# A change to a kernel

A Trainium2 kernel in raw Bass. Each change is traced through the code before it is run; then its result is given, and at the end why.

## The inputs

From the reference program:

~~~python
D_MODEL = 1024
BATCH = 1
SEQ = 256
DEPTH = 2
N_BRANCH = 4
HEAD_DIM = 64
BRANCH_WIDTH = D_MODEL // N_BRANCH
N_HEADS = BRANCH_WIDTH // HEAD_DIM
NORM_EPS = 1e-6
RW_DECAY_LORA = 64
RW_AAA_LORA = 64
RW_GATE_LORA = 128
RW_DECAY_SCALE = 0.606531
RW_LN_EPS = 64e-5
SB_BLOCK = 128
RET_CHUNK = 128
RET_GN_EPS = 1e-5
ROPE_BASE = 10000.0
CONV_WIDTH = 31
CONV_LN_EPS = 1e-5
D_FF = 2816
N_EXPERTS = 8
TOP_K = 2
D_FF_EXPERT = 1408
MOE_BLOCK = 256
RW_IN = 3 * BRANCH_WIDTH + RW_DECAY_LORA + RW_AAA_LORA + RW_GATE_LORA
SB_IN = 3 * BRANCH_WIDTH
RET_IN = 4 * BRANCH_WIDTH
CONV_IN = 2 * BRANCH_WIDTH
N_IN = RW_IN + SB_IN + RET_IN + CONV_IN
MIX_SPLITS = [RW_IN, RW_IN + SB_IN, RW_IN + SB_IN + RET_IN]
RW_SPLITS = [BRANCH_WIDTH, 2 * BRANCH_WIDTH, 3 * BRANCH_WIDTH,
             3 * BRANCH_WIDTH + RW_DECAY_LORA, 3 * BRANCH_WIDTH + RW_DECAY_LORA + RW_AAA_LORA]
DEPTH_2 = 1
N_HEADS_2 = 8
N_KV_GROUPS = 2
GROUP_SIZE = N_HEADS_2 // N_KV_GROUPS
CMP_STRIDE = 16
def setup_inputs(seed=0):
    out = dict(first_inputs(seed))
    for name, value in second_inputs(seed + 1).items():
        if name != "x":
            out[name + "_2"] = value
    return out
def setup_inputs(seed=0):
    import zlib
    import numpy as np
    out = dict(_drawn_inputs(seed))
    spreads = {}
    factors = {'rw_w2': 3.013,
     'rw_k_k': 15.136,
     'rw_ln_b': 8.0,
     'sb_q_norm': 3.072,
     'sb_k_norm': 2.737,
     'conv_b': 7.087,
     'conv_ln_b': 8.0,
     'q_norm_gain_2': 8.0,
     'k_norm_gain_2': 8.0,
     'cmp_b1_2': 8.0,
     'lru_ba_2': 64.0,
     'lru_bx_2': 45.236,
     'rel_bias_2': 5.845}
    for name, (base, spread) in spreads.items():
        noise = np.random.default_rng([zlib.crc32(name.encode()), seed]).standard_normal(out[name].shape)
        drawn = base * np.exp(spread * noise) if base else spread * noise
        out[name] = __import__('jax').numpy.asarray(drawn.astype(out[name].dtype))
    for name, factor in factors.items():
        out[name] = (out[name] * factor).astype(out[name].dtype)
    return out
~~~

## The kernel

This version passes the check below. Parts that the changes do not touch are left out, as marked.

~~~python
import concourse.bass as bass
import numpy as np
from concourse import mybir
F32 = mybir.dt.float32
U32 = mybir.dt.uint32
I32 = mybir.dt.int32
F32R = mybir.dt.float32r
ALU = mybir.AluOpType
ACT = mybir.ActivationFunctionType
AX = mybir.AxisListType
P = 128
T = 256
# ... lines 13 to 16 left out
RING = 11
HIS = 3
HD = 64
CH = 32
NCH = T // CH
# ... lines 22 to 25 left out
TAPS = 31
# ... lines 27 to 45 left out
PCOL = {}
# ... lines 47 to 55 left out
QCOL = {}
# ... lines 57 to 71 left out
EPS_COL = {"norm": 0, "sbq": 1, "rwln": 2, "gn": 3, "one": 4}
# ... lines 73 to 101 left out
    before = (same & (i[:, None] < i[None, :])).astype(np.float32)
    upto = (same & (i[:, None] <= i[None, :])).astype(np.float32)
# ... lines 104 to 106 left out
    put("eps", np.tile(np.array([NORM_EPS, NORM_EPS * HD, RW_LN_EPS, GN_EPS, 1.0, 0, 0, 0], np.float32), (P, 1)))
# ... lines 108 to 119 left out
    def done(self, engine, name=None, by=1):
        self.count[engine] += by
        if name:
            assert (self.section, name) not in self.steps, name
            self.steps[self.section, name] = (engine, self.count[engine])
        return self.sem[engine], by
    def after(self, name, section=None):
        engine, n = self.known[section or self.section, name] if self.known is not None else ("pe", 1)
        return self.sem[engine], n
def program(nc, dram, known):
    plan = Plan(nc, known)
    after, done = plan.after, plan.done
    blk_in = [nc.alloc_semaphore(f"block_in_slot{s}") for s in range(RING)]
    blk_used = nc.alloc_semaphore("blocks_used")
    sb = lambda name, *dims: nc.alloc_sbuf_tensor(name, [P, int(np.prod(dims))], F32)[:, :]
# ... lines 135 to 149 left out
    banks = {n: nc.alloc_psum_tensor(f"bank_{n}", [P, 512], F32)[:, :] for n in ("P0", "P1", "Z0", "Z1", "O", "C", "Y", "X")}
# ... lines 151 to 153 left out
    C = lambda name, i=0, n=None: col(cst, CCOL, name, i, n)
    eps = lambda name: C("eps", EPS_COL[name], 1)
# ... lines 156 to 204 left out
    cut.at = at
# ... lines 206 to 208 left out
    cut.at[0] = start + a * n
# ... lines 210 to 213 left out
    pe.matmul(out, hi, x_hi, start=start, stop=False, skip_group_check=True)
    pe.matmul(out, hi, x_lo, start=False, stop=False, skip_group_check=True)
    return pe.matmul(out, lo, x_hi, start=False, stop=stop, skip_group_check=True)
def load_blocks(env, sp, first, last):
    for n in range(first, last):
        if n >= RING:
            sp.wait_ge(env["blk_used"], n - RING + 1)
        sp.dma_start(env["ring"][:, n % RING, :], env["dram"]["stream"][n]).then_inc(env["blk_in"][n % RING], 16)
class Blocks:
# ... lines 223 to 225 left out
    def next(self):
        slot, r = (self.first + self.n) % RING, (self.first + self.n) // RING
        self.pe.wait_ge(self.env["blk_in"][slot], (r + 1) * 16)
        self.n += 1
        return self.env["ring"][:, slot, :]
    def col(self):
        return self.next().rearrange("p (k n) -> p k n", k=KD)
    def split(self, k=KD):
        slot, part = (self.first + self.n) % RING, self.splits % len(self.slots)
# ... lines 235 to 237 left out
        return (self.slots[part].rearrange("p (k n) -> p k n", k=k),
                self.env["ring_lo"][:, slot, :].rearrange("p (k n) -> p k n", k=k))
# ... lines 240 to 246 left out
class HiParts:
# ... lines 248 to 250 left out
        self.done = env["sem"]("blocks_hi_parts_written", section)
    def upto(self, count):
        env, a = self.env, self.a
        for i in range(self.n, min(count, len(self.blocks))):
            n = self.first + self.blocks[i]
            slot = n % RING
            a.wait_ge(env["blk_in"][slot], (n // RING + 1) * 16)
            if i >= len(self.slots):
                a.wait_ge(env["blk_used"], self.first + self.blocks[i - len(self.slots)] + 1)
            elif self.first:
                a.wait_ge(env["blk_used"], self.first)
            a.activation(self.slots[i % len(self.slots)], env["ring"][:, slot, :], ACT.Copy)\
             .then_inc(self.done, 1)
            self.n = i + 1
class LoParts:
# ... lines 266 to 269 left out
        self.done = env["sem"]("blocks_lo_parts_written", section)
    def upto(self, count):
        env, v = self.env, self.v
        for i in range(self.n, min(count, len(self.blocks))):
            slot = (self.first + self.blocks[i]) % RING
            v.wait_ge(self.hi_done, i + 1)
# ... lines 276 to 282 stand in the diff
    after, done, ident, C = env["after"], env["done"], env["ident"], env["C"]
    cut = carver(env)
    cut.at[0] = SPARE_AT
# ... lines 286 to 308 left out
def mix_section(env, layer):
    nc, dram, x, banks, h_hi, h_lo = (env[n] for n in ("nc", "dram", "x", "banks", "h_hi", "h_lo"))
    after, done, C, eps, ident, col, plan = (env[n] for n in ("after", "done", "C", "eps", "ident", "col", "plan"))
    first = MIX1_AT if layer else 0
    P0, P1, Z0, Z1, BO, BC, BY, BX = (banks[n] for n in ("P0", "P1", "Z0", "Z1", "O", "C", "Y", "X"))
    pair = lambda b: b.rearrange("p (j t) -> p j t", j=2)
    quad = lambda b: b.rearrange("p (j t) -> p j t", j=4)
    cut = carver(env)
    prm = env["params"][:, layer]
    R = lambda name, i=0, n=1: col(prm, PCOL, name, i, n)
# ... lines 319 to 321 left out
    KR = cut(2, NCH, 2, P)
    BK = cut(2, 2, NCH, P)
# ... lines 324 to 327 left out
    MT = cut(2, 4, P)
# ... lines 329 to 331 left out
    yT = MT[:, 0].rearrange("p a n -> p (a n)").rearrange("p (j t) -> p j t", j=2)
    cut.at[0] = region_at
# ... lines 334 to 337 left out
    cut.at[0] = max(cut.at[0], region_end)
# ... lines 339 to 343 left out
    rg, acc, scr = (cut(2, T) for _ in range(3))
# ... lines 345 to 348 left out
    assert cut.at[0] <= SPARE_AT, cut.at[0]
    cut.at[0] = SPARE_AT
    sbqn, sbkn = cut(2, T), cut(2, T)
# ... lines 352 to 358 stand in the diff
    mview = merged.rearrange("p k t -> p (k t)")
    rq, rkk, rqr, rkr = (mview[:, i * 512:(i + 1) * 512].rearrange("p (j t) -> p j t", j=2) for i in range(4))
    sqx = merged
# ... lines 362 to 368 left out
    def gpsimd(g):
# ... lines 370 to 372 left out
        if layer == 0:
            g.memset(KR, 0.0).then_inc(*done("pool"))
        g.memset(BK, 0.0).then_inc(*done("pool"))
        g.memset(u[:, :, 0:PAD], 0.0).then_inc(*done("pool", "zeroed"))
    def tensor(pe):
# ... lines 378 to 389 left out
        def project_values():
            for b in range(4):
                hi, lo = blocks.split(2)
                for i in range(2):
                    k = 2 * b + i
                    for a in range(TT2):
                        s = slice(a * P, (a + 1) * P)
                        mm = three_passes(pe, (P0, P1)[a], h_hi[:, k, s], h_lo[:, k, s], hi[:, i, :], lo[:, i, :],
# ... lines 398 to 403 left out
        for k in range(KD):
# ... lines 405 to 408 left out
            mm = pe.matmul(BX[:, 0:T], C("ones"), sqx[:, k, :], start=(k == 0), stop=(k == KD - 1))
        mm.then_inc(*done("pe", "ssx"))
        bank_of = [P0, P1]
        readers = {}
        def take(bank, reader):
            if bank.tensor.name in readers:
                pe.wait_ge(*after(readers[bank.tensor.name]))
            readers[bank.tensor.name] = reader
# ... lines 417 to 443 left out
        pe.matmul(BX, C("headones"), flat(scr), start=True, stop=True).then_inc(*done("pe", "kk_ss"))
# ... lines 445 to 456 left out
        pe.matmul(BC, C("headones"), flat(scr), start=True, stop=True).then_inc(*done("pe", "rkr_sum"))
# ... lines 458 to 463 left out
        take(BX, "sbq_rms")
        pe.wait_ge(*after("sbq_sq"))
        pe.matmul(BX, C("headones"), flat(sbo), start=True, stop=True).then_inc(*done("pe", "sbq_ss"))
        in_proj("conv_a")
        take(BX, "sbk_rms")
        pe.wait_ge(*after("sbk_sq"))
        pe.matmul(BX, C("headones"), flat(sbo), start=True, stop=True).then_inc(*done("pe", "sbk_ss"))
        in_proj("conv_b")
# ... lines 472 to 486 left out
        def apply(branch, y, ready):
            pe.wait_ge(*after(ready))
            w = [blocks.next(), blocks.next()]
            for q in range(4):
                bank = bank_of[turn[0] % 2]
                turn[0] += 1
                take(bank, f"applied_{branch}_{q}")
                for j in range(2):
                    d = 2 * q + j
                    for c in range(2):
                        mm = pe.matmul(bank[:, j * T:(j + 1) * T], w[c][:, d * P:(d + 1) * P], y[:, c, :],
                                       start=(c == 0), stop=(c == 1))
                        if c == 0:
                            blocks.release(mm)
                mm.then_inc(*done("pe", f"p_{branch}_{q}"))
            blocks.unreleased += 2
        def gram(c):
            z = Z0 if c % 2 == 0 else Z1
# ... lines 505 to 517 stand in the diff
            take(o, f"BK_{c}")
            for w in range(2):
                for j in range(2):
                    mm = pe.transpose(quad(o)[:, 2 * w + j, :], BK[:, w, j, c, :], ident)
# ... lines 522 to 526 left out
        def mt_of(g, k):
            return [G[:, 4 * g + i, 0, :] for i in range(4)] if k == 0 else [MT[:, k % 2, i, :] for i in range(4)]
        def squares(g, k):
# ... lines 530 to 535 left out
            for i in range(4):
                mm = pe.matmul(quad(BC)[:, i, :], mt[i], m[i], start=True, stop=True)
            mm.then_inc(*done("pe", f"p_M_{g}_{k}"))
            if k < 4:
                take(BX, f"MT_{g}_{k}")
                for i in range(4):
                    mm = pe.matmul(quad(BX)[:, i, :], m[i], mt[i], start=True, stop=True)
                mm.then_inc(*done("pe", f"p_MT_{g}_{k}"))
        def inverse(g, k):
# ... lines 545 to 547 left out
            for i in range(4):
                mm = pe.matmul(quad(BY)[:, i, :], M[:, k % 2, i, :], TI[:, 4 * g + i, :], start=True, stop=True)
# ... lines 550 to 585 left out
        take(Z1, "ret_std")
        pe.wait_ge(*after("ret_sq"))
        pe.matmul(Z1, C("headones"), flat(scr), start=True, stop=True).then_inc(*done("pe", "ret_ss"))
# ... lines 589 to 609 stand in the diff
            take(z, f"sb_sp_{hh}")
            pe.matmul(z[:, 0:T], sbk[b:b + HD, j, 0:P], sbq[b:b + HD, j, :], start=True, stop=False,
                      skip_group_check=True)
# ... lines 613 to 623 left out
        def scan_rhs(c):
            take(BC, f"rhs_{c}")
            if c:
                pe.wait_ge(*after(f"S_{c}"))
                for j in range(2):
                    pe.matmul(BC[:, 0:HD], KR[:, j, c, 0, :], S[:, c % 2, j, :], start=(j == 0), stop=False)
# ... lines 630 to 634 left out
        def scan_state(c):
            pe.wait_ge(*after(f"sa_{c}"))
            if c < NCH - 1:
                take(BC, f"S_{c + 1}")
                for j in range(2):
                    o = BC[:, (2 + j) * HD:(3 + j) * HD]
                    pe.matmul(o, BK[:, 0, j, c, :], sa, start=True, stop=False)
                    mm = pe.matmul(o, BK[:, 1, j, c, :], Vst[:, c, :], start=False, stop=True)
                mm.then_inc(*done("pe", f"p_S_{c + 1}"))
            y = BY[:, c * HD:(c + 1) * HD]
            if c:
                for j in range(2):
                    pe.matmul(y, KR[:, j, c, 1, :], S[:, c % 2, j, :], start=(j == 0), stop=False)
# ... lines 648 to 666 left out
        stream = gate_stream()
        def gate_products(count):
            for _ in range(count):
                next(stream)
# ... lines 671 to 675 left out
        for c in range(NCH):
            hh = c // 2
            scan_rhs(c)
# ... lines 679 to 692 stand in the diff
            take(bank, f"yT_{a}")
            pe.wait_ge(*after("yn"))
            for i in range(4):
                mm = pe.transpose(bank[0:HD, i * P:(i + 1) * P], yst[:, 4 * a + i, :], ident)
            mm.then_inc(*done("pe", f"p_yT_{a}"))
        gate_products(16)
        apply("rw", gg, "rw_out")
# ... lines 700 to 718 left out
        for q in range(4):
            pe.wait_ge(*after(f"sqx2_{q}"))
            for j in range(2):
                mm = pe.matmul(Z0[:, 0:T], C("ones"), sqx2[:, 2 * q + j, :], start=(q + j == 0), stop=(q + j == 4))
# ... lines 723 to 725 left out
    def scalar(a):
        def link(ins, name=None):
            ins.then_inc(*done("act", name))
            a.wait_ge(plan.sem["act"], plan.count["act"])
        def act(out, in_, func, name=None, **kw):
            link(a.activation(out, in_, func, **kw), name)
        hi = HiParts(env, a, first, MIX_SPLIT)
        if layer == 0:
            a.wait_ge(env["sem"]("early_constants_in", "load"), 16)
        act(small[:, 16:17], C("ones", 0, 1), ACT.Sqrt)
        for q in range(4):
            a.wait_ge(*(after(f"x_{q}", "dense") if layer else after(f"x_{2 * q + 1}", "load")))
            act(sqx[:, 2 * q:2 * q + 2, :], x[:, 2 * q:2 * q + 2, :], ACT.Square, f"sqx_{q}")
        hi.upto(2)
        a.wait_ge(*after("ssx"))
        act(az[:, 0:T], BX[:, 0:T], ACT.Sqrt, "x_rms", scale=1.0 / D, bias=eps("norm"))
# ... lines 742 to 747 left out
        for q in range(4):
            hi.upto(2 * q + 4)
            a.wait_ge(*after(f"p_rw_raw{q}"))
            act(praw[:, 2 * q:2 * q + 2, 1:T + 1], pair((P0, P1)[q % 2]), ACT.Copy, f"rw_raw{q}")
        hi.upto(10)
        a.wait_ge(*after("kkr"))
        act(scr, kk, ACT.Square, "kk_sq")
        hi.upto(12)
        a.wait_ge(*after("p_sbq_raw"))
        act(sbq, pair(P0), ACT.Copy, "sbq_raw")
        act(sbo, sbq, ACT.Square, "sbq_sq")
        act(pm[0:64, 4, :], pm[0:64, 4, :], ACT.Tanh, "lora_w_in")
        act(pm[:, 5, :], pm[:, 5, :], ACT.Tanh, "lora_g_th", scale=0.5)
        hi.upto(14)
        a.wait_ge(*after("p_sbk_raw"))
        act(sbk, pair(P1), ACT.Copy, "sbk_raw")
        a.wait_ge(*after("w0h"))
        a.wait_ge(*after("lora_w"))
        for j in range(2):
            act(sig[:, j, :], Z0[:, j * T:(j + 1) * T], ACT.Tanh, "thw" if j else None, scale=0.5, bias=w0h[:, j:j + 1])
        a.wait_ge(*after("lora_a"))
        for j in range(2):
            act(av[:, j, :], Z1[:, j * T:(j + 1) * T], ACT.Tanh, "tha" if j else None, scale=0.5,
                bias=w0h[:, 2 + j:3 + j])
        a.wait_ge(*after("kk_ss"))
        act(kn, pair(BX), ACT.Sqrt, "kk_norm")
        hi.upto(15)
        a.wait_ge(*after("cum"))
        act(eP, cumL, ACT.Exp, scale=-RW_SCALE)
        act(eN, cumL, ACT.Exp, scale=RW_SCALE)
        act(eM, prev, ACT.Exp, "decays", scale=-RW_SCALE)
        hi.upto(17)
        for i in range(2):
            a.wait_ge(*after(f"p_values_{i}"))
            act(values[:, :, i, :], pair((P0, P1)[i]), ACT.Copy, f"values_{i}")
        a.wait_ge(*after("lora_g"))
        act(gg, pair(BO), ACT.Copy, "g")
        for i, (name, out, b) in enumerate((("rq_raw", rq, P0), ("rk_raw", rkk, P1), ("rg", rg, P0))):
# ... lines 786 to 788 left out
        act(acc, rg, ACT.Tanh, "rg_th", scale=0.5)
        a.wait_ge(*after("sbq_ss"))
        act(sbqn, pair(BX), ACT.Sqrt, "sbq_rms", bias=eps("sbq"))
        act(sbo, sbk, ACT.Square, "sbk_sq")
        hi.upto(26)
        a.wait_ge(*after("p_conv_a"))
        act(u[:, :, PAD:PAD + T], pair(P1), ACT.Copy, "conv_a")
        a.wait_ge(*after("sbk_ss"))
        act(sbkn, pair(BX), ACT.Sqrt, "sbk_rms", scale=1.0 / HD, bias=eps("norm"))
        hi.upto(28)
        a.wait_ge(*after("p_conv_b"))
# ... lines 800 to 806 stand in the diff
            act(gates[:, slot, d:d + 2, :], pair((P1, P0)[gturn(q) % 2]), ACT.Tanh, f"gate_{q}", scale=0.5)
        gturn = lambda q: q if q < 8 else q + 8
        for c in range(NCH):
            hi.upto(28 + c)
            a.wait_ge(*after(f"p_BK_{c}"))
            act(BK[:, :, :, c, :], quad((BO, BC)[c % 2]).rearrange("p (w j) n -> p w j n", w=2), ACT.Copy, f"BK_{c}")
# ... lines 813 to 815 left out
        def m_copy(g, k):
            a.wait_ge(*after(f"p_M_{g}_{k}"))
            act(M[:, k % 2], quad(BC), ACT.Copy, f"M_{g}_{k}")
# ... lines 819 to 835 left out
        act(scr, rkk, ACT.Square, "ret_sq")
        m_copy(1, 2)
        hi.upto(43)
        a.wait_ge(*after("ret_ss"))
        act(rq, pair(Z1), ACT.Sqrt, "ret_std", scale=1.0 / HD, bias=eps("gn"))
# ... lines 841 to 853 stand in the diff
                hi.upto(44 + 12 * c // 8)
                a.wait_ge(*after(f"sb_z_{hh}"))
                act(exz, (Z0, Z1)[hh % 2][:, 0:384], ACT.Abs)
                act(exz, exz, ACT.Exp, scale=-1.0)
                act(exz, exz, ACT.Ln, f"sb_ln_{hh}", bias=eps("one"))
            if c % 2 == 1:
                hi.upto(44 + (12 * c + 6) // 8)
                a.wait_ge(*after(f"sb_cum_{hh}"))
# ... lines 862 to 869 stand in the diff
        a.wait_ge(*after("sb_o_3"))
        act(sbo, pair(BO), ACT.Copy, "sb_out")
        a.wait_ge(*after("y_var"))
        act(small[:, 8:16], small[:, 0:8], ACT.Sqrt, "y_std", scale=1.0 / HD, bias=eps("rwln"))
        hi.upto(58)
# ... lines 875 to 881 left out
        act(small[:, 16:17], C("ones", 0, 1), ACT.Sqrt)
        for q in range(4):
            hi.upto(62 + 2 * q)
            a.wait_ge(*after(f"x_{q}"))
            act(sqx2[:, 2 * q:2 * q + 2, :], x[:, 2 * q:2 * q + 2, :], ACT.Square, f"sqx2_{q}")
# ... lines 887 to 890 left out
        act(az[:, 0:T], Z0[:, 0:T], ACT.Sqrt, "x2_rms", scale=1.0 / D, bias=eps("norm"))
        h_part("h2_hi", "h2")
    def vector(v):
        def link(ins, name=None):
            ins.then_inc(*done("dve", name))
            v.wait_ge(plan.sem["dve"], plan.count["dve"])
        tt = lambda out, a0, a1, op, name=None: link(v.tensor_tensor(out, a0, a1, op), name)
        ts = lambda out, a0, s1, s2, op0, op1=None, name=None: link(
            v.tensor_scalar(out, a0, s1, s2, op0) if op1 is None else v.tensor_scalar(out, a0, s1, s2, op0, op1), name)
        stt = lambda out, a0, s, a1, op0, op1, name=None: link(
            v.scalar_tensor_tensor(out=out, in0=a0, scalar=s, in1=a1, op0=op0, op1=op1), name)
        MUL, ADD, SUB, MAX = ALU.mult, ALU.add, ALU.subtract, ALU.max
        lo = LoParts(env, v, first, MIX_SPLIT)
        def h_part(name, hi_name, q):
            v.wait_ge(*after(f"{hi_name}_{q}"))
            k = slice(2 * q, 2 * q + 2)
            tt(h_lo[:, k, :], merged[:, k, :], h_hi[:, k, :].bitcast(F32), SUB, f"{name}_{q}")
        def normed(gain, name):
            link(v.reciprocal(az[:, 0:T], az[:, 0:T]))
            for k in range(KD):
                stt(merged[:, k, :], x[:, k, :], R(gain, k), az[:, 0:T], MUL, MUL, f"{name}_{k // 2}" if k % 2 else None)
# ... lines 912 to 918 left out
        ts(w0h, R("w0", 0, 4), 0.5, None, MUL, name="w0h")
        v.wait_ge(*after("praw_zeroed"))
        for q in range(4):
            lo.upto(2 * q + 4)
            v.wait_ge(*after(f"rw_raw{q}"))
            tt(scr, praw[:, 2 * q:2 * q + 2, 0:T], praw[:, 2 * q:2 * q + 2, 1:T + 1], SUB)
            for j in range(2):
                out = vv[:, j, :] if q == 2 else pm[:, 2 * q + j - (2 if q == 3 else 0), :]
                stt(out, scr[:, j, :], R("mu", 2 * q + j), praw[:, 2 * q + j, 1:T + 1], MUL, ADD,
# ... lines 928 to 959 left out
        for hh in range(4):
            lo.upto(18 + hh)
            j, b, c0 = hh // 2, (hh % 2) * HD, hh * CH
            tt(KR[b:b + HD, j, :, 0, c0:c0 + CH], chunks(kk, j, b), chunks(eM, j, b), MUL)
            tt(KR[b:b + HD, j, :, 1, c0:c0 + CH], chunks(pm, j, b), chunks(eP, j, b), MUL)
            tt(BK[b:b + HD, 0, j, :, c0:c0 + CH], chunks(kk, j, b), chunks(av, j, b), MUL)
            tt(BK[b:b + HD, 1, j, :, c0:c0 + CH], chunks(kp, j, b), chunks(eN, j, b), MUL,
# ... lines 967 to 978 left out
        ts(acc, acc, 0.5, 0.5, MUL, ADD)
        tt(rg, rg, acc, MUL, "rg_silu")
        def sb_norm(name, i):
            rms, raw = (sbqn, sbq) if name == "sbq" else (sbkn, sbk)
            if i == 0:
                v.wait_ge(*after(f"{name}_rms"))
            if i < 2:
                link(v.reciprocal(rms[:, i, :], rms[:, i, :]))
            else:
                stt(raw, raw, R("sb_q" if name == "sbq" else "sb_k"), rms, MUL, MUL, f"{name}_n")
        lo.upto(26)
        cos, sin = (C(n).unsqueeze(1).broadcast_to([P, 2, T]) for n in ("cos", "sin"))
        for raw, out, bank, swap, name in ((rq, rqr, BO, "swap_q", "rot_q"), (rkk, rkr, BC, "swap_k", "rot_k")):
            tt(out, raw, cos, MUL)
            v.wait_ge(*after(swap))
            tt(scr, pair(bank), sin, MUL, name)
            tt(out, out, scr, ADD, name + "_in")
        lo.upto(28)
        v.wait_ge(*after("conv_b"))
        stt(u[:, :, PAD:PAD + T], acc, 1.0, u[:, :, PAD:PAD + T], ADD, MUL)
        def taps(first, last):
            for k in range(first, last):
                for j in range(2):
                    w = R("dw", j * TAPS + k)
                    if k == 0:
                        ts(acc[:, j, :], u[:, j, 0:T], w, None, MUL)
                    else:
                        stt(acc[:, j, :], u[:, j, k:k + T], w, acc[:, j, :], MUL, ADD)
        for c in range(NCH):
            lo.upto(28 + c)
            v.wait_ge(*after(f"p_gram_{c}"))
            tt(G[:, c], quad((Z0, Z1)[c % 2]), C("grams").rearrange("p (a n) -> p a n", a=4), MUL, f"gram_{c}")
            if c % 4 == 3:
                g = c // 4
                v.wait_ge(*after(f"p_A_{g}"))
# ... lines 1014 to 1020 stand in the diff
        def mt_copy(g, k):
            v.wait_ge(*after(f"p_MT_{g}_{k}"))
            link(v.tensor_copy(MT[:, k % 2], quad(BX)), f"MT_{g}_{k}")
        def inverse_add(g, k):
            v.wait_ge(*after(f"p_TI_{g}_{k}"))
            t = TI[:, 4 * g:4 * g + 4, :]
            tt(t, t, quad(BY), ADD, f"TI_{g}_{k}")
# ... lines 1028 to 1035 left out
        def apply(branch, slot, banks2, pairs=range(4)):
            for q in pairs:
                v.wait_ge(*after(f"p_{branch}_{q}"))
                bank = pair(banks2[q % 2])
                last = branch == "rw"
                gt = gates[:, slot, 2 * q:2 * q + 2, :]
                out = merged[:, 2 * q:2 * q + 2, :]
                if branch == "ret":
                    stt(out, gt, 1.0, bank, ADD, MUL, f"applied_{branch}_{q}")
                else:
                    stt(scr, gt, 1.0, bank, ADD, MUL, f"applied_{branch}_{q}")
                    tt(out, out, scr, ADD, f"merged_{q}" if last else None)
                    if last and q:
                        h_part("m_lo", "m_hi", q - 1)
            if last:
                h_part("m_lo", "m_hi", 3)
# ... lines 1052 to 1057 left out
        for k in range(1, 5):
            inverse_add(0, k)
            lo.upto(37 + k)
            if k < 3:
                mt_copy(0, k + 1)
# ... lines 1063 to 1071 stand in the diff
        stt(rkk, pair(Z0), -1.0 / HD, rq, MUL, ADD, "ret_xc")
        inverse_add(1, 1)
        mt_copy(1, 2)
# ... lines 1075 to 1077 left out
        link(v.reciprocal(rq, rq))
        for j in range(2):
            stt(rkk[:, j, :], rkk[:, j, :], R("ret_gn", j), rq[:, j, :], MUL, MUL)
        tt(rg, rg, rkk, MUL, "ret_out")
        inverse_add(1, 2)
# ... lines 1083 to 1106 stand in the diff
            ts(rhsn, BC[:, 0:HD], -1.0, None, MUL, name=f"rhs_{c}")
            if c and c < NCH - 1:
                for j in range(2):
                    ts(Se[:, j, :], S[:, c % 2, j, :], dec[:, j, c:c + 1], None, MUL)
            if c % 2 == 0:
# ... lines 1112 to 1117 stand in the diff
                v.wait_ge(*after(f"sb_ln_{hh}"))
                stt(az, z, 0.0, exz, MAX, ADD, f"sb_sp_{hh}_raw")
# ... lines 1120 to 1125 stand in the diff
                    o = BC[:, (2 + j) * HD:(3 + j) * HD]
                    d = dec[:, j, c:c + 1]
                    if c == 0:
# ... lines 1129 to 1134 stand in the diff
        link(v.tensor_reduce(small[:, 0:8], yst, AX.X, ADD))
        ts(small[:, 0:8], small[:, 0:8], 1.0 / HD, None, MUL)
        tt(yst, yst, small[:, 0:8].unsqueeze(2).broadcast_to([P, NCH, HD]), SUB)
        tt(ysq, yst, yst, MUL)
        link(v.tensor_reduce(small[:, 0:8], ysq, AX.X, ADD), "y_var")
        lo.upto(58)
# ... lines 1141 to 1147 stand in the diff
                src = (Z0, Z1)[a][0:HD, :].rearrange("p (c n) -> p c n", c=4)[:, :, hh * CH:(hh + 1) * CH]
                dst = yT[(hh % 2) * HD:(hh % 2 + 1) * HD, hh // 2, a * P:(a + 1) * P].rearrange("p (c t) -> p c t", c=4)
                link(v.tensor_copy(dst, src), f"yT_{a}" if hh == 3 else None)
        for j in range(2):
            ts(yT[:, j, :], yT[:, j, :], R("rw_ln_w", j), R("rw_ln_b", j), MUL, ADD)
# ... lines 1153 to 1159 stand in the diff
        for q in range(4):
            lo.upto(62 + 2 * q)
            v.wait_ge(*after(f"p_x_{q}"))
            xs = x[:, 2 * q:2 * q + 2, :]
            stt(xs, pair((P1, P0)[q % 2]), 0.5, xs, MUL, ADD, f"x_{q}")
# ... lines 1165 to 1181 left out
def gathered_sections(env):
    x, wt, parts, banks, rg, rt = (env[n] for n in ("x", "wt", "parts", "banks", "router_gain", "token_rms"))
    after, done, C, eps, ident, col, plan = (env[n] for n in ("after", "done", "C", "eps", "ident", "col", "plan"))
    P0, P1, Z0, Z1, BO, BC, BY, BX = (banks[n] for n in ("P0", "P1", "Z0", "Z1", "O", "C", "Y", "X"))
    QUAD = 4
    wide = lambda g: 256 if g < GROUPS - 1 else 128
    group_banks = (P0, P1)
    x_banks = (BO, BC, Z0, Z1)
    gain = lambda k: col(env["params"][:, 1], PCOL, "norm_ffn", k, 1)
    cut = carver(env)
# ... lines 1192 to 1211 left out
    cut.at[0] = PARAMS2_AT
# ... lines 1213 to 1215 left out
    tm_bank = lambda a, half: (BO, BC, BY, BX)[2 * a + half]
# ... lines 1217 to 1234 left out
    def routing_tensor(pe):
# ... lines 1236 to 1267 left out
        pe.matmul(Z0[:, 16:24], C("ones"), chosen[:, 1, :], start=False, stop=True).then_inc(*done("pe", "ranks"))
        pe.wait_ge(*after("parts"))
    def routing_scalar(a):
# ... lines 1271 to 1277 left out
        a.activation(rt, ss[:, 0, :], ACT.Sqrt, scale=1.0 / D, bias=eps("norm")).then_inc(*done("act", "token_root"))
# ... lines 1279 to 1284 left out
        for i in range(2):
            a.activation(vec[0:8, i, 0:VEC], (P0, P1)[i][0:8, 0:VEC], ACT.Copy).then_inc(*done("act", "vec" if i else None))
# ... lines 1287 to 1289 left out
    def routing_vector(v):
        def link(ins, name=None):
            ins.then_inc(*done("dve", name))
            v.wait_ge(plan.sem["dve"], plan.count["dve"])
        tt = lambda out, a0, a1, op, name=None: link(v.tensor_tensor(out, a0, a1, op), name)
        ts = lambda out, a0, s1, s2, op0, op1=None, name=None: link(
            v.tensor_scalar(out, a0, s1, s2, op0) if op1 is None else v.tensor_scalar(out, a0, s1, s2, op0, op1), name)
        stt = lambda out, a0, s, a1, op0, op1, name=None: link(
            v.scalar_tensor_tensor(out=out, in0=a0, scalar=s, in1=a1, op0=op0, op1=op1), name)
        MUL, ADD, SUB, MAX = ALU.mult, ALU.add, ALU.subtract, ALU.max
# ... lines 1300 to 1438 left out
        hi = HiParts(env, a, MOE_AT, range(EXPERTS * EXP_BLOCKS), slots=slots)
# ... lines 1440 to 1468 left out
    def vector(v):
        def link(ins, name=None):
            ins.then_inc(*done("dve", name))
            v.wait_ge(plan.sem["dve"], plan.count["dve"])
        tt = lambda out, a0, a1, op, name=None: link(v.tensor_tensor(out, a0, a1, op), name)
        ts = lambda out, a0, s1, s2, op0, op1=None, name=None: link(
            v.tensor_scalar(out, a0, s1, s2, op0) if op1 is None else v.tensor_scalar(out, a0, s1, s2, op0, op1), name)
        stt = lambda out, a0, s, a1, op0, op1, name=None: link(
            v.scalar_tensor_tensor(out=out, in0=a0, scalar=s, in1=a1, op0=op0, op1=op1), name)
        MUL, ADD, SUB, MAX = ALU.mult, ALU.add, ALU.subtract, ALU.max
        lo = LoParts(env, v, MOE_AT, range(EXPERTS * EXP_BLOCKS), slots=slots)
# ... lines 1480 to 1522 left out
    after, done, ident, plan = (env[n] for n in ("after", "done", "ident", "plan"))
# ... lines 1524 to 1526 left out
    cut = carver(env)
    cut.at[0] = SPARE_AT
# ... lines 1529 to 1570 left out
        hi = env["dense_hi_parts"]
# ... lines 1572 to 1578 left out
        lo = env["dense_lo_parts"]
# ... lines 1580 to 1597 left out
def overflow_section(env):
# ... lines 1599 to 1602 left out
    up_banks, Z0, Z1 = (banks["P0"], banks["P1"]), banks["Z0"], banks["Z1"]
# ... lines 1604 to 1608 left out
    cut = carver(env)
    h = cut(KD, T)
    cut.at[0] = env["overflow_at"]
# ... lines 1612 to 1615 left out
    def sync(sp):
        with sp.Fori(0, EXPERTS) as e:
            for n in range(EXP_BLOCKS):
# ... lines 1619 to 1621 left out
                sp.dma_start(w[:, n % SLOTS, :], env["dram"]["stream"][block]).then_inc(block_in[n % SLOTS], 16)
# ... lines 1623 to 1660 left out
    def scalar(a):
        with a.Fori(0, EXPERTS) as e:
            for g in range(GROUPS):
                a.wait_ge(groups_in, a.snap(e * GROUPS + (g + 1)))
                for t in range(TT2):
                    a.activation(sl[:, t, 0:wide(g)], up_banks[t][:, 0:wide(g)], ACT.Silu, scale=rt[:, t:t + 1]).then_inc(gated, 1)
# ... lines 1667 to 1689 left out
def second_section(env):
    nc, dram, x, banks, h_hi, h_lo = (env[n] for n in ("nc", "dram", "x", "banks", "h_hi", "h_lo"))
    after, done, C, eps, ident, col, plan = (env[n] for n in ("after", "done", "C", "eps", "ident", "col", "plan"))
    P0, P1, Z0, Z1, BO, BC, BY, BX = (banks[n] for n in ("P0", "P1", "Z0", "Z1", "O", "C", "Y", "X"))
    pair = lambda b: b.rearrange("p (j t) -> p j t", j=2)
    cut = carver(env)
    cut.at[0] = PARAMS2_AT
    prm = cut(QN)
    cut.at[0] = 0
    R = lambda name, i=0, n=1: col(prm, QCOL, name, i, n)
# ... lines 1700 to 1711 left out
    cut.at[0] = -(-cut.at[0] // 8) * 8
# ... lines 1713 to 1726 left out
    gn = cut(4, T)
# ... lines 1728 to 1739 left out
    cut.at[0] = tabs_at
# ... lines 1741 to 1766 left out
        def take(bank, reader):
            if bank.tensor.name in readers:
                pe.wait_ge(*after(readers[bank.tensor.name]))
            readers[bank.tensor.name] = reader
# ... lines 1771 to 1987 left out
        def link(ins, name=None):
            ins.then_inc(*done("act", name))
            a.wait_ge(plan.sem["act"], plan.count["act"])
        def act(out, in_, func, name=None, **kw):
            link(a.activation(out, in_, func, **kw), name)
        hi = env["second_hi_parts"]
# ... lines 1994 to 2066 left out
        for n, out, bias, lru_banks in (("r", ru, "ba", (Z0, Z1)), ("i", iu, "bx", (BC, BO))):
# ... lines 2068 to 2106 left out
    def vector(v):
        def link(ins, name=None):
            ins.then_inc(*done("dve", name))
            v.wait_ge(plan.sem["dve"], plan.count["dve"])
        tt = lambda out, a0, a1, op, name=None: link(v.tensor_tensor(out, a0, a1, op), name)
        ts = lambda out, a0, s1, s2, op0, op1=None, name=None: link(
            v.tensor_scalar(out, a0, s1, s2, op0) if op1 is None else v.tensor_scalar(out, a0, s1, s2, op0, op1), name)
        stt = lambda out, a0, s, a1, op0, op1, name=None: link(
            v.scalar_tensor_tensor(out=out, in0=a0, scalar=s, in1=a1, op0=op0, op1=op1), name)
        MUL, ADD, SUB, MAX = ALU.mult, ALU.add, ALU.subtract, ALU.max
        lo = env["second_lo_parts"]
# ... lines 2118 to 2164 left out
        y, z, z2, acc = (sp8[:, 4 * i:4 * i + 4] for i in range(1, 5))
# ... lines 2166 to 2241 left out
        for n in range(16):
# ... lines 2243 to 2247 left out
            if 1 <= n <= 8 and n % 2:
# ... lines 2249 to 2253 left out
                stt(tmp[:, j, :], tmp[:, j, :], 2.0, rec, MUL, MUL)
# ... lines 2255 to 2261 left out
        for i in range(2):
            v.wait_ge(*after("p_o_15" if i else "p_o_7"))
            tt(o[:, 2 * i:2 * i + 2, :], gn[:, 2 * i:2 * i + 2, :], pair((BO, BX)[i]), MUL, f"o_{i}")
        for name, gate in (("yb", mg), ("ya", mga)):
            for i in range(4):
                v.wait_ge(*after(f"p_{name}_{i}"))
                bank = pair((P1, P0)[i % 2])
                g2 = gate[:, 2 * i:2 * i + 2, :]
                out = sqx[:, 2 * i:2 * i + 2, :]
                if name == "yb":
                    stt(out, g2, 1.0, bank, ADD, MUL, f"yb_{i}")
                else:
                    stt(tmp[:, 0:2, :], g2, 1.0, bank, ADD, MUL, f"ya_{i}")
# ... lines 2275 to 2278 left out
        for i in range(4):
# ... lines 2280 to 2282 left out
            stt(xs, pair((P1, P0)[i % 2]), 0.5, xs, MUL, ADD, f"x_{i}")
# ... lines 2284 to 2288 left out
def _colblocks(w):
    n = w.shape[1] // P
    return w.reshape(KD, P, n, P).transpose(2, 1, 0, 3).reshape(n, P, D)
# ... lines 2292 to 2294 left out
def _rowblocks(w):
    return w.reshape(-1, P, D)
def _chans(a, n):
    return a.reshape(n, P).T
def lay_out(i):
    stream = []
    def expert(w1, w3, w2):
        a, b, c = _colblocks(w1), _colblocks(w3), _rowblocks(w2)
        for f in range(len(c)):
            stream.extend([a[f:f + 1], b[f:f + 1]])
            if f:
                stream.append(c[f - 1:f])
        stream.append(c[len(c) - 1:])
    for l in range(LAYERS):
        win = _colblocks(i["w_in"][l])
# ... lines 2310 to 2316 stand in the diff
        else:
            for e in range(EXPERTS):
                w1, w3, c = i["moe_w1"][0][e], i["moe_w3"][0][e], _rowblocks(i["moe_w2"][0][e])
                for kind, n in expert_order():
                    cols = slice(256 * n, min(256 * n + 256, FF_TILES * P))
                    stream.append(c[n:n + 1] if kind == "down" else
# ... lines 2323 to 2325 left out
    qb = _colblocks(w[:, 0:512][:, heads])
    kv = _colblocks(w[:, 512:1280])
    gnb = _colblocks(w[:, 1280:1792][:, heads])
    ub, glb = _colblocks(w[:, 1816:2328]), _colblocks(w[:, 2328:2840])
    ga, gb = _colblocks(w[:, 2840:3864]), _colblocks(w[:, 3864:4888])
    cw = i["cmp_w1_2"].reshape(2, 4, 4, P, 256).transpose(0, 1, 3, 2, 4).reshape(2, 4, P, D)
    vb = _wideblocks(np.concatenate([w[:, 896:1024], w[:, 1152:1280]], 1))
    br = _colblocks(np.concatenate([w[:, 1792:1816], np.zeros((D, P - 24), np.float32)], 1))
    stream += [kv[0:2], qb, kv[2:3], kv[4:5], vb, br, cw[0], gnb[0:2], cw[1], gnb[2:4], ub, glb, gb, ga,
               _rowblocks(i["w_proj_b_2"]), _rowblocks(i["w_proj_a_2"][heads]), _colblocks(i["w_out_2"])]
    stream = np.concatenate(stream, 0)
    prm = np.zeros((LAYERS, P, PN), np.float32)
    for l in range(LAYERS):
# ... lines 2339 to 2344 left out
        for name, key in (("w0", "rw_w0"), ("a0", "rw_a0"), ("k_k", "rw_k_k"), ("k_a", "rw_k_a"), ("r_k", "rw_r_k"),
                          ("rw_ln_w", "rw_ln_w"), ("rw_ln_b", "rw_ln_b"), ("ret_gn", "ret_gn"), ("conv_b", "conv_b"),
                          ("conv_ln_w", "conv_ln_w"), ("conv_ln_b", "conv_ln_b")):
# ... lines 2348 to 2350 left out
        put("dw", i["conv_dw"][l].reshape(TAPS, 2, P).transpose(2, 1, 0).reshape(P, 2 * TAPS))
# ... lines 2352 to 2366 left out
    for name, key in (("conv_b", "conv_b_2"), ("ba", "lru_ba_2"), ("bx", "lru_bx_2"), ("lambda", "lru_lambda_2")):
# ... lines 2368 to 2390 left out
def kernel(**inputs):
# ... lines 2392 to 2394 left out
    stream, prm, p2 = lay_out(i)
# ... lines 2396 to 2405 left out
~~~

## The check

Each version is built for the chip and then run in the instruction-level simulator with its race detector on. The run must end, and the outputs must be finite and agree with the reference within bounds. A version can fail by a data race, a semaphore race, a deadlock, NaN or inf, wrong values, a read of memory that it has not written, or a refusal by the build. The simulator fills memory that was never written with NaN and refuses most reads of bytes that still belong to an earlier tile. The race detector takes semaphore waits and drains, with what follows from them, as order. Queue order serves between TensorE's matmuls and transposes, except in the row-tile case below; on another engine it does not order a compute instruction's write after an earlier compute instruction's read, whatever the distance. It also counts as data races, when nothing orders them, two engines on one PSUM bank and 32-partition quadrant, reads included; two matmuls from different row tiles of one tiling mode into one bank and quadrant; and two Pool instructions in which different Q7 cores both read or both write the same 16 partitions, the cores being counted from each operand's start partition. A wait on an engine's compute instruction covers its earlier compute instructions. Most reads of SBUF or PSUM bytes last written under another tensor's name are refused, padding included.

## Change 1, to the kernel above

~~~diff
--- before.py
+++ after.py
@@ -276,7 +276,8 @@
             v.tensor_tensor(env["ring_lo"][:, slot, :], env["ring"][:, slot, :], self.slots[i % len(self.slots)].bitcast(F32),
                             ALU.subtract).then_inc(self.done, 1)
             self.n = i + 1
-MIX_SPLIT = [n for n in range(74) if n not in (42, 43, 44, 45, 60, 61, 64, 65)]
+GRAM_EXTRA = 3
+MIX_SPLIT = [n for n in range(74) if n not in (42, 43, 52, 53, 60, 61, 64, 65)]
 SEC_SPLIT = [*range(11), 15, 16, 21, 22, *range(23, 47), *range(55, 63)]
 def load_section(env):
     nc, dram, x, ring, banks = env["nc"], env["dram"], env["x"], env["ring"], env["banks"]
@@ -352,7 +353,8 @@
     uflat, rflat = u.rearrange("p j t -> p (j t)"), rv.rearrange("p a t -> p (a t)")
     A1 = sbo.rearrange("p j t -> p (j t)").rearrange("p (i n) -> p i n", i=4)
     exz = vv.rearrange("p j t -> p (j t)")[:, 0:384]
-    at_ = uflat[:, 0:384]
+    at_ = sbqn.rearrange("p j t -> p (j t)")[:, 0:384]
+    conv_std = MT[:, 1].rearrange("p a n -> p (a n)")[:, 0:T]
     S = rflat[:, 0:256].rearrange("p (a j n) -> p a j n", a=2, j=2)
     Se = rflat[:, 256:384].rearrange("p (j n) -> p j n", j=2)
     rhsn, sa = rflat[:, 384:448], rflat[:, 448:512]
@@ -505,13 +507,14 @@
             take(z, f"gram_{c}")
             for w in range(2):
                 for j in range(2):
-                    mm = pe.matmul(z[:, w * T:(w + 1) * T], BK[:, w, j, c, :],
-                                   KR[:, j, c].rearrange("p w n -> p (w n)"), start=(j == 0), stop=(j == 1))
+                    own = slice(j * HD, (j + 1) * HD)
+                    mm = pe.matmul(quad(z)[:, 2 * w:2 * w + 2, own], BK[:, w, j, c, :], KR[:, j, c, :, own], start=True, stop=True)
             mm.then_inc(*done("pe", f"p_gram_{c}"))
             if c % 4 == 0:
                 take(BX, f"A_{c // 4}")
             for j in range(2):
-                mm = pe.matmul(quad(BX)[:, c % 4, :], KR[:, j, c, 0, :], BK[:, 0, j, c, :], start=(j == 0), stop=(j == 1))
+                own = slice(j * HD, (j + 1) * HD)
+                mm = pe.matmul(quad(BX)[:, c % 4, own], KR[:, j, c, 0, :], BK[:, 0, j, c, own], start=True, stop=True)
             if c % 4 == 3:
                 mm.then_inc(*done("pe", f"p_A_{c // 4}"))
             o = BO if c % 2 == 0 else BC
@@ -589,21 +592,22 @@
         inverse(1, 2)
         squares(1, 3)
         gate(15)
-        take(Z0, "conv_xc")
-        pe.wait_ge(*after("conv_y"))
-        for j in range(2):
-            mm = pe.matmul(Z0[:, 0:T], C("ones"), acc[:, j, :], start=(j == 0), stop=(j == 1))
-        mm.then_inc(*done("pe", "conv_sum"))
         inverse(1, 3)
         squares(1, 4)
-        take(Z1, "conv_std")
-        pe.wait_ge(*after("conv_sq"))
-        for j in range(2):
-            mm = pe.matmul(Z1[:, 0:T], C("ones"), scr[:, j, :], start=(j == 0), stop=(j == 1))
-        mm.then_inc(*done("pe", "conv_ss"))
         inverse(1, 4)
         apply("ret", rg, "ret_out")
-        apply("conv", acc, "conv_out")
+        def conv_sum():
+            take(BX, "conv_xc")
+            pe.wait_ge(*after("conv_y"))
+            for j in range(2):
+                mm = pe.matmul(BX[:, 0:T], C("ones"), acc[:, j, :], start=(j == 0), stop=(j == 1))
+            mm.then_inc(*done("pe", "conv_sum"))
+        def conv_squares():
+            take(BX, "conv_std")
+            pe.wait_ge(*after("conv_sq"))
+            for j in range(2):
+                mm = pe.matmul(BX[:, T:2 * T], C("ones"), scr[:, j, :], start=(j == 0), stop=(j == 1))
+            mm.then_inc(*done("pe", "conv_ss"))
         def sb_z(hh):
             z = Z0 if hh % 2 == 0 else Z1
             b, j = (hh % 2) * HD, hh // 2
@@ -679,14 +683,20 @@
             if c % 2 == 0:
                 sb_z(hh)
             gate_products(6)
+            if c == 2:
+                conv_sum()
+            if c == 3:
+                conv_squares()
             scan_sa(c)
             if c % 2 == 1:
                 sb_cum(hh)
-            gate_products(6)
+            gate_products(7 if c < 3 or c == 4 else 6)
             scan_state(c)
             if c % 2 == 1:
                 attend(hh, sbv, at_, f"sb_a_{hh}", f"sb_o_{hh}")
-        gate_products(16)
+            if c == 4:
+                apply("conv", acc, "conv_out")
+        gate_products(12)
         apply("sb", sbo, "sb_out")
         for a in range(2):
             bank = (Z0, Z1)[a]
@@ -800,7 +810,7 @@
         a.wait_ge(*after("rg_silu"))
         act(acc, pair(P0), ACT.Tanh, "conv_b", scale=0.5)
         def gate(q):
-            slot, d = (q // 4) % 2, 2 * (q % 4)
+            slot, d = (0, 1, 1, 0)[q // 4], 2 * (q % 4)
             a.wait_ge(*after(f"p_gate_{q}"))
             if q >= 8:
                 a.wait_ge(*after(f"applied_{('conv', 'ret')[slot]}_3"))
@@ -841,13 +851,7 @@
         m_copy(1, 3)
         hi.upto(44)
         gate(7)
-        a.wait_ge(*after("conv_xc"))
-        act(scr, acc, ACT.Square, "conv_sq")
         m_copy(1, 4)
-        a.wait_ge(*after("conv_ss"))
-        act(at_[:, 0:T], Z1[:, 0:T], ACT.Sqrt, "conv_std", scale=1.0 / T, bias=eps("gn"))
-        a.wait_ge(*after("conv_lin"))
-        act(scr, acc, ACT.Tanh, "conv_th", scale=0.5)
         for c in range(NCH):
             hh = c // 2
             if c % 2 == 0:
@@ -862,8 +866,17 @@
                 if hh:
                     a.wait_ge(*after(f"sb_o_{hh - 1}"))
                 act(at_, (Z0, Z1)[hh % 2][:, 0:384], ACT.Exp, f"sb_a_{hh}")
-            if c not in (0, 4):
-                q = 8 + (c - 1 if c < 4 else c - 2)
+            if c == 2:
+                a.wait_ge(*after("conv_xc"))
+                act(scr, acc, ACT.Square, "conv_sq")
+            if c == 3:
+                a.wait_ge(*after("conv_ss"))
+                act(conv_std, BX[:, T:2 * T], ACT.Sqrt, "conv_std", scale=1.0 / T, bias=eps("gn"))
+            if c == 4:
+                a.wait_ge(*after("conv_lin"))
+                act(scr, acc, ACT.Tanh, "conv_th", scale=0.5)
+            if c not in (0, 5):
+                q = 8 + (c - 1 if c < 5 else c - 2)
                 hi.upto(44 + 2 * (q - 7))
                 gate(q)
         hi.upto(56)
@@ -1014,7 +1027,7 @@
                 A = M[:, 0] if g == 0 else A1
                 tt(A, quad(BX), C("negstrict").unsqueeze(1).broadcast_to([P, 4, P]), MUL, f"A_{g}")
             lo.upto(29 + c)
-            taps(3 * c, 3 * c + 3)
+            taps(2 * c + min(c, GRAM_EXTRA), 2 * c + 2 + min(c + 1, GRAM_EXTRA))
         def inverse_start(g):
             tt(TI[:, 4 * g:4 * g + 4, :], G[:, 4 * g:4 * g + 4, 0, :], ident.unsqueeze(1).broadcast_to([P, 4, P]), ADD,
                f"TI_{g}_0")
@@ -1063,9 +1076,7 @@
             if k < 4:
                 ret_s(k)
                 sb_norm("sbq", k - 1)
-            taps(22 + 2 * k, min(24 + 2 * k, TAPS))
-        for j in range(2):
-            ts(acc[:, j, :], acc[:, j, :], 0.5, R("conv_b", j), MUL, ADD, name="conv_y" if j else None)
+            taps(14 + GRAM_EXTRA + 2 * k, 16 + GRAM_EXTRA + 2 * k)
         mt_copy(1, 1)
         lo.upto(42)
         v.wait_ge(*after("ret_sum"))
@@ -1083,24 +1094,12 @@
         mt_copy(1, 3)
         sb_norm("sbk", 1)
         lo.upto(44)
-        v.wait_ge(*after("conv_sum"))
-        for j in range(2):
-            stt(acc[:, j, :], Z0[:, 0:T], -1.0 / T, acc[:, j, :], MUL, ADD, "conv_xc" if j else None)
         inverse_add(1, 3)
-        v.wait_ge(*after("conv_std"))
-        link(v.reciprocal(at_[:, 0:T], at_[:, 0:T]))
-        for j in range(2):
-            stt(acc[:, j, :], acc[:, j, :], R("conv_ln_w", j), at_[:, 0:T], MUL, MUL)
-        for j in range(2):
-            ts(acc[:, j, :], acc[:, j, :], R("conv_ln_b", j), None, ADD, name="conv_lin" if j else None)
         inverse_add(1, 4)
         apply("ret", 1, (P1, P0), range(2))
         sb_norm("sbk", 2)
-        v.wait_ge(*after("conv_th"))
-        ts(scr, scr, 0.5, 0.5, MUL, ADD)
-        tt(acc, acc, scr, MUL, "conv_out")
         apply("ret", 1, (P1, P0), range(2, 4))
-        apply("conv", 0, (P1, P0))
+        scan_taps = 24 + GRAM_EXTRA
         for c in range(NCH):
             hh = c // 2
             v.wait_ge(*after(f"p_rhs_{c}"))
@@ -1112,6 +1111,15 @@
                 z = (Z0, Z1)[hh % 2][:, 0:384]
                 v.wait_ge(*after(f"sb_z_{hh}"))
             lo.upto(44 + (12 * c + 6) // 8)
+            if c < 2:
+                taps(scan_taps + 2 * c, min(scan_taps + 2 * c + 1, TAPS))
+            if c == 2:
+                for j in range(2):
+                    ts(acc[:, j, :], acc[:, j, :], 0.5, R("conv_b", j), MUL, ADD, name="conv_y" if j else None)
+            if c == 4:
+                v.wait_ge(*after("conv_th"))
+                ts(scr, scr, 0.5, 0.5, MUL, ADD)
+                tt(acc, acc, scr, MUL, "conv_out")
             v.wait_ge(*after(f"p_sa_{c}"))
             link(v.tensor_copy(sa, BC[:, HD:2 * HD]), f"sa_{c}")
             if c % 2 == 0:
@@ -1120,6 +1128,19 @@
                 for o in (0, T):
                     tt(az[:, o:o + P], az[:, o:o + P], C("strictT"), MUL, f"sb_sp_{hh}" if o else None)
             lo.upto(44 + (12 * c + 12) // 8)
+            if c < 2:
+                taps(min(scan_taps + 2 * c + 1, TAPS), min(scan_taps + 2 * c + 2, TAPS))
+            if c == 2:
+                v.wait_ge(*after("conv_sum"))
+                for j in range(2):
+                    stt(acc[:, j, :], BX[:, 0:T], -1.0 / T, acc[:, j, :], MUL, ADD, "conv_xc" if j else None)
+            if c == 3:
+                v.wait_ge(*after("conv_std"))
+                link(v.reciprocal(conv_std, conv_std))
+                for j in range(2):
+                    stt(acc[:, j, :], acc[:, j, :], R("conv_ln_w", j), conv_std, MUL, MUL)
+                for j in range(2):
+                    ts(acc[:, j, :], acc[:, j, :], R("conv_ln_b", j), None, ADD, name="conv_lin" if j else None)
             if c < NCH - 1:
                 v.wait_ge(*after(f"p_S_{c + 1}"))
                 for j in range(2):
@@ -1129,6 +1150,8 @@
                         ts(S[:, 1, j, :], o, d, None, MUL, name="S_1" if j else None)
                     else:
                         stt(S[:, (c + 1) % 2, j, :], o, d, Se[:, j, :], MUL, ADD, f"S_{c + 1}" if j else None)
+            if c == 4:
+                apply("conv", 0, (P1, P0))
         lo.upto(56)
         v.wait_ge(*after("p_y_7"))
         link(v.tensor_copy(yst, BY.rearrange("p (c v) -> p c v", c=NCH)), "y")
@@ -1141,7 +1164,7 @@
         v.wait_ge(*after("y_std"))
         link(v.reciprocal(small[:, 8:16], small[:, 8:16]))
         tt(yst, yst, small[:, 8:16].unsqueeze(2).broadcast_to([P, NCH, HD]), MUL, "yn")
-        apply("sb", 0, (P0, P1))
+        apply("sb", 1, (P0, P1))
         for a in range(2):
             v.wait_ge(*after(f"p_yT_{a}"))
             for hh in range(4):
@@ -1153,7 +1176,7 @@
         tt(yT, yT, bonus, ADD)
         tt(gg, gg, yT, MUL, "rw_out")
         lo.upto(60)
-        apply("rw", 1, (P1, P0))
+        apply("rw", 0, (P1, P0))
         if layer:
             tt(env["router_gain"], R("router", 0, 64).rearrange("p (k e) -> p k e", k=KD),
                R("norm_ffn", 0, 8).unsqueeze(2).broadcast_to([P, KD, EXPERTS]), MUL, "router_gain")
@@ -2310,7 +2333,7 @@
         wide = _wideblocks(np.concatenate([i["w_in"][l][:, 1536:1792], i["w_in"][l][:, 2304:2560]], 1))
         stream += [win[0:12], wide, win[14:18], win[20:26]]
         g, b = i["w_gate"][l], i["w_branch"][l]
-        stream += [_colblocks(g[3]), _colblocks(g[2]), _rowblocks(b[2]), _rowblocks(b[3]), _colblocks(g[1]),
+        stream += [_colblocks(g[3]), _colblocks(g[2]), _rowblocks(b[2]), _colblocks(g[1]), _rowblocks(b[3]),
                    _colblocks(g[0])[:6], _rowblocks(b[1]), _colblocks(g[0])[6:], _rowblocks(b[0]), _colblocks(i["w_out"][l])]
         if l == 0:
             expert(i["ffn_w1"][0], i["ffn_w3"][0], i["ffn_w2"][0])
~~~

### Trace

1. The diff in order:
   - `MIX_SPLIT`: 44,45 become split and 52,53 become unsplit. `GRAM_EXTRA = 3` is new.
   - `at_` moves from `u` to `sbqn[0:384]`. `conv_std` is the first 256 words of `MT[:,1]`.
   - PE gram and `A` products write only the `own` 64 columns, with start and stop both true.
   - PE: `conv_sum` and `conv_squares` move from Z0/Z1 to the two halves of BX, called at c=2 and c=3. `apply("conv")` moves to the end of c=4. Gate product counts change.
   - ACT: the gate slot map changes. The conv square, sqrt and tanh move to c=2, 3 and 4, and the gate skip moves from c=4 to c=5.
   - DVE: taps are respread. Conv normalisation moves into the scan at c=2 to 4. `apply("sb")` uses slot 1 and `apply("rw")` slot 0.
   - `lay_out`: `g[1]` comes before `b[3]`.

2. Stream order. The mix blocks are 12 + 4 (wide) + 4 + 6 = 26, then `g[3]` 26–33, `g[2]` 34–41, `b[2]` 42–43, `g[1]` 44–51, `b[3]` 52–53, `g[0][:6]` 54–59, `b[1]` 60–61, `g[0][6:]` 62–63, `b[0]` 64–65 and `w_out` 66–73. The exclusions 42, 43, 52, 53, 60, 61, 64, 65 are exactly the branch rows. The list has 66 entries.

3. Gate products. Per trip 6+7 at c=0, 1, 2 and 4, otherwise 6+6. Sums are 13, 26, 39, 51, 64, 76, 88, 100; then +12 = 112 and +16 = 128. At 64, eight blocks (44–51) are consumed and `apply("conv")` takes 52 and 53. At 112, blocks 54–59 are done and `apply("sb")` takes 60 and 61. The counts match the layout.

4. Gate banks. `gturn(q)=q+8` for q ≥ 8. Gates 8–11 now come after one apply, so the turn is q+4, of the same parity. Gate 12 has turn 20, even, P1. The banks agree on PE, ACT and DVE.

5. Gate slots. (0,1,1,0) puts q 8–11 (`g[1]`, sb) in slot 1 behind `applied_ret_3`, and q 12–15 (rw) in slot 0 behind `applied_conv_3`. DVE reads slot 1 for sb and slot 0 for rw. The map is consistent.

6. Taps. Gram trips: c=0 gives 0–3, c=1 3–6, c=2 6–9, c=3 9–11, and c=7 ends at 14+2+3 = 19. Then k=1 gives 19–21 and k=4 gives 25–27. In the scan `scan_taps`=27: c=0 takes 27 and 28, c=1 takes 29 and 30. All 31 taps run once. Since `u` is read until c=1, moving `at_` off `u` fits.

7. BX and `scr`. `take(BX,"conv_xc")` waits on the last BX reader. `take(BX,"conv_std")` waits on `conv_xc`, so the second write does not meet the DVE read of the first half. ACT's `conv_sq` write to `scr` follows its own wait on `ret_ss`, and `conv_th` follows `conv_ss`. These uses are ordered.

8. `conv_std` in `MT[:,1]`. Its last PE reader is `squares(1,4)`, earlier than `conv_squares`; ACT waits for `conv_ss`, which covers it. DVE's `MT_1_3` copy is older still. Any further view of `MT[:,1]` is in lines left out.

9. Lost wait. Earlier `apply("conv", acc, "conv_out")` stood before `sb_z(0)` and so covered `sbk_n`. Is `sbk_n` still ordered before `sb_z(0)`? The last `applied_ret` wait inside `apply("ret")` is `applied_ret_1`, before `sb_norm("sbk", 2)` on DVE. Lines 671–675 and 630–634, where a wait could stand, are left out, so this stays undecided.

10. Gram blocks. Both j halves now start in one bank, with disjoint columns and single-shot groups. `start` clears written bits, not data, over the whole bank (the Trainium skill, PSUM page), and nothing later accumulates there. `KR` and `BK` hold head hh at partitions (hh%2)·64 and columns hh·32, so the j half occupies columns 64j to 64j+63, and the off blocks are zero for the products. The masked result should be the same.

11. Now ACT's waits against DVE's split work. ACT, counts reached by `hi.upto`: before the loop 44. At c=0, `44 + 12*0//8` = 44, and no gate. At c=1, `44 + (12+6)//8` = 46, then q=8 gives 44+2 = 46. At c=2, `44 + 24//8` = 47. After `sb_ln_1` comes the new `if c == 2: a.wait_ge(*after("conv_xc"))`. Only behind it stands `hi.upto(44 + 2*(9-7))` = 48. So ACT has issued 47 hi parts when it waits on `conv_xc`.

12. DVE at c=2: after `p_rhs_2`, `sb_z_1` and `lo.upto(44 + 30//8)` = 47, it makes `conv_y`, `sa_2` and `sb_sp_1`. Then comes `lo.upto(44 + (12 * c + 12) // 8)` = 44 + 36//8 = 48, and only after that the new block that waits for `conv_sum` and writes `conv_xc`. `lo.upto` stood at 47, so i=47 runs `v.wait_ge(self.hi_done, i + 1)`, a wait for 48.

13. Can the 48th hi part come from elsewhere? Both classes are built with `first` and `MIX_SPLIT`, whose length 66 does not cap the count. The ACT loop lines from the `for c` line to the gate are all printed, and no other `hi.upto` lies between 47 and the wait. At c=1 DVE asked for 47 (44 + 24//8), which ACT gives at the top of c=2, so the earlier trip passes. At c=2 ACT waits for `conv_xc`, DVE waits for hi part 48 and each stands in front of the other's increment. Before the change ACT had no wait on `conv_xc` there, and reached 48 after `p_gate_9`.

14. Does PE break the cycle? It only increments its own steps; hi parts are incremented solely by ACT's `activation(...).then_inc(self.done, 1)`. The cycle is closed in both layers, met first in layer 0.

15. The neighbours for comparison. At c=3 DVE needs 50 (44 + 48//8). ACT waits there only for `conv_ss`, a PE step after `conv_sq`, then reaches q=10, 50. At c=4 ACT waits for `conv_lin`, made at c=3. Those trips would go through; only c=2 binds.

16. Weighing. The undecided `sbk_n` order rests on unseen lines and would at most be a possible race. The c=2 cycle is certain on every schedule by printed numbers (47 given, 48 wanted). The forecast is that the run stops with ACT on `conv_xc` and DVE on the hi-part semaphore.

Verdict before the run: it deadlocks (chance of passing: 3 in 100).

### Result

The version deadlocked.

~~~text
DeadlockException: Deadlock detected!
simulate(): machine quiescent with 21 timeline(s) still parked — deadlock:
  core 0 I-176: parked on SemWait { wait: SyncWait { sync_type: semaphore, id: 116, ant_name: Some("blocks_used"), wait_mode: sem_ge_imm, wait_value: Some(49), wait_reg: None }, receive_overhead_ns: 0 }
  core 0 I-2120: parked on SemWait { wait: SyncWait { sync_type: semaphore, id: 102, ant_name: Some("dve_steps"), wait_mode: sem_ge_imm, wait_value: Some(231), wait_reg: None }, receive_overhead_ns: 12 }
  core 0 I-523: parked on SemWait { wait: SyncWait { sync_type: semaphore, id: 102, ant_name: Some("dve_steps"), wait_mode: sem_ge_imm, wait_value: Some(335), wait_reg: None }, receive_overhead_ns: 35 }
[cut]
~~~

## Trying a fix

Steps 11 to 14 found it. `blocks_used` at 49 is `sp` awaiting a slot for block 59. Targets 231 and 335 are unreached `dve_steps`; owners and the vector line are cut. ACT must supply part 48 before waiting on `conv_xc`.

~~~diff
--- before.py
+++ after.py
@@ -868,4 +868,5 @@
                 act(at_, (Z0, Z1)[hh % 2][:, 0:384], ACT.Exp, f"sb_a_{hh}")
             if c == 2:
+                hi.upto(48)
                 a.wait_ge(*after("conv_xc"))
                 act(scr, acc, ACT.Square, "conv_sq")
~~~

Part 48 is block 49; with three hi slots, likely the `HIS` default, it needs `blocks_used` 47, and the count is 47 before `conv_sum`. DVE then passes 48 and writes `conv_xc`. Recounted later trips close: 50, 51, 53, 54 and 56 are each supplied without a later DVE step. The remaining risks are the unseen `sbk_n` wait before `sb_z(0)` and unseen views of `MT[:, 1]`; a pass is more likely than not. Chance of passing: 77 in 100.

The patched version passed the check.

The run confirms the cure: part 48 can be issued before the `conv_xc` wait (no chip run). The patch only brings part 48 forward on ACT, and no part of the change is given up. The three hi slots in the forecast were a guess at left-out lines; the pass does not prove that number. Moving DVE's second `lo.upto` behind its `c == 2` block would also serve, untested.

## Why change 1 failed

The rule comes from `HiParts.upto` and `LoParts.upto`: the hi-part semaphore rises only through ACT's own activations, so ACT must issue every part that DVE asks for ahead of a step before it waits on that step. Before the change, ACT's trip at `c == 2` held no wait on `conv_xc`. A chip would hang too (not run): the Trainium skill's page on debugging hangs lists an unsatisfiable set of semaphore waits as a cause.

The trace in hindsight. The forecast was right, by the true cause. Steps 11 and 12 decided it, and step 13 ruled out another source. One phrase of step 13 is false: "reached 48 after `p_gate_9`". In the kernel before the change `hi.upto(44 + 2 * (q - 7))` stands before `gate(q)`, so 48 is reached before the wait on `p_gate_9`. Step 15's "waits there only for `conv_ss`" is also false: at c=3 ACT waits for `sb_cum_1` and `sb_o_0` as well, though neither closes a cycle. Step 14's "It only increments its own steps" leaves out `blocks_used`, which PE raises through `blocks.release(mm)` (its body is left out) and on which `HiParts.upto` waits; that count is not part of the cycle. Steps 4 and 8 rest partly on left-out lines (`gate_stream`, the body of `squares`). Step 9 left the order of `sbk_n` before `sb_z(0)` open. The patched version leaves that arrangement as it was and met no race in the simulator, which says nothing final about the chip.

To carry over. When a wait is added or moved on an engine that hands counted parts to another, compare the count the waiting engine has already issued with the count the other engine demands before the awaited step, at each trip if the wait stands in a loop.
